# A change to a kernel

A Trainium2 kernel in raw Bass. Each change is traced through the code before it is run; then its result is given, and at the end why.

## The inputs

From the reference program:

~~~python
D_MODEL = 2048
BATCH = 1
SEQ = 512
DEPTH = 1
DEC_BATCH = 8
DEC_SEQ = 1
PAST_LEN = 4096
PAGE_SIZE = 128
GROUP_WIDTH = D_MODEL // 4
SSD_WIDTH = GROUP_WIDTH
SSD_HEAD_DIM = 64
SSD_HEADS = SSD_WIDTH // SSD_HEAD_DIM
SSD_GROUPS = 2
SSD_STATE = 64
SSD_CONV = 4
SSD_CHUNK = 128
XBC_WIDTH = SSD_WIDTH + 2 * SSD_GROUPS * SSD_STATE
S5_WIDTH = GROUP_WIDTH
S5_CH = 16
S5_GROUPS = S5_WIDTH // S5_CH
S5_STATE = 64
SC_WIDTH = GROUP_WIDTH
SC_CONV = 3
POOL_WIDTH = GROUP_WIDTH
POOL_WINDOWS = (2, 4, 8, 16)
POOL_GROUP = POOL_WIDTH // len(POOL_WINDOWS)
POOL_HIST = max(POOL_WINDOWS) - 1
N_MEM = 256
XA_HEADS = 4
XA_HEAD_DIM = D_MODEL // XA_HEADS
D_FF = 4 * D_MODEL
EPS = 1e-6
IN_SPLIT_SIZES = (SSD_WIDTH, XBC_WIDTH, SSD_HEADS, S5_WIDTH, SC_WIDTH, SC_WIDTH, SC_WIDTH, POOL_WIDTH)
IN_WIDTH = sum(IN_SPLIT_SIZES)
kernel_name = 'hymba_ssd_s5_conv_pool_step'
~~~

The reference program's inputs, by name, type and shape:

~~~text
x_prompt: float32 [1, 512, 2048]
x_sample: float32 [8, 1, 2048]
mem_prompt: float32 [1, 256, 2048]
state_ssd_conv: float32 [1, 8, 3, 768]
state_ssd: float32 [1, 8, 8, 64, 64]
state_s5_re: float32 [1, 8, 32, 64]
state_s5_im: float32 [1, 8, 32, 64]
state_sconv: float32 [1, 8, 2, 512]
state_pool: float32 [1, 8, 15, 512]
cache_mem_k: float32 [1, 8, 256, 4, 512]
cache_mem_v: float32 [1, 8, 256, 4, 512]
norm_mix_g: float32 [1, 2048]
w_in: float32 [1, 2048, 3848]
ssd_conv_w: float32 [1, 4, 768]
ssd_conv_b: float32 [1, 768]
ssd_dt_bias: float32 [1, 8]
ssd_a_log: float32 [1, 8]
ssd_d: float32 [1, 8]
s5_lam_re: float32 [1, 32, 64]
s5_lam_im: float32 [1, 32, 64]
s5_log_dt: float32 [1, 32]
s5_b_re: float32 [1, 32, 64, 16]
s5_b_im: float32 [1, 32, 64, 16]
s5_c_re: float32 [1, 32, 16, 64]
s5_c_im: float32 [1, 32, 16, 64]
s5_d: float32 [1, 512]
s5_w_glu: float32 [1, 512, 512]
s5_b_glu: float32 [1, 512]
sc_conv_w: float32 [1, 3, 512]
pool_w: float32 [1, 4, 128, 128]
pool_scale: float32 [1, 512]
mix_out_g: float32 [1, 2048]
w_out: float32 [1, 2048, 2048]
norm_xa_g: float32 [1, 2048]
norm_mem_g: float32 [1, 2048]
w_q: float32 [1, 2048, 2048]
w_k: float32 [1, 2048, 2048]
w_v: float32 [1, 2048, 2048]
w_o: float32 [1, 2048, 2048]
norm_mlp_g: float32 [1, 2048]
w_up: float32 [1, 2048, 8192]
w_down: float32 [1, 8192, 2048]
final_norm_g: float32 [2048]
~~~

## The kernel

This version passes the check below. Parts that the changes do not touch are left out, as marked.

~~~python
from contextlib import ExitStack
import numpy as np
import concourse.bass as bass
from concourse import mybir
from concourse.alu_op_type import AluOpType as ALU
F32 = mybir.dt.float32
F32R = mybir.dt.float32r
ACT = mybir.ActivationFunctionType
AX = mybir.AxisListType
P = 128
D = 2048
KT = D // P
SEQ = 512
NS = 8
TOK = SEQ + NS
HALF = TOK // 2
NMEM = 256
GW = 512
# ... lines 19 to 21 left out
NH = 8
HD = 64
CH = 128
NC = SEQ // CH
NST = 16
XAH = 4
XAD = D // XAH
SCALE = float(XAD) ** -0.5
POOL_W = (2, 4, 8, 16)
PH = 15
C_Z, C_XBC, C_DT, C_U5, C_B, C_C, C_HV, C_POOL = 0, 512, 1280, 1288, 1800, 2312, 2824, 3336
IN_W = 3848
# ... lines 34 to 36 left out
O_IN, O_KV, O_OUT, O_Q, O_O, O_MLP = 0, 30, 38, 54, 70, 86
PI2_A = 6.28125
PI2_B = float((np.float32(2 * np.pi - PI2_A).view(np.uint32) & np.uint32(0xFFFFE000)).view(np.float32))
# ... lines 40 to 46 stand in the diff
    c = np.zeros((P, 1264), np.float32)
    c[:, 0:128] = np.eye(P)
# ... lines 49 to 71 left out
        at = self.n[k]
# ... lines 73 to 83 left out
def build(nc, io, consts_ap, outs):
    xscr = nc.dram_tensor("xscr", [P, KT, TOK], F32, kind="Internal").ap()
    uscr = nc.dram_tensor("uscr", [IN_W, TOK], F32, kind="Internal").ap()
    zscr = nc.dram_tensor("zscr", [NS, GW], F32, kind="Internal").ap()
    bscr = nc.dram_tensor("bscr", [NS, 2, P], F32, kind="Internal").ap()
    dscr = nc.dram_tensor("dscr", [128], F32, kind="Internal").ap()
    yscr = nc.dram_tensor("yscr", [NS, NH, 64], F32, kind="Internal").ap()
    base = 1152
    R_H = base
    R_A = R_H + KT * TOK * 4
    R_B = R_A + 2 * KT * TOK * 4
    R_W = R_B + 2 * KT * TOK * 4
    R_S = R_W + 10 * 4096
    here = {"at": R_S}
    def at(name, shape, off, dt=F32):
        return nc.alloc_sbuf_tensor_at(name, shape, dt, offset=off)
# ... lines 100 to 108 left out
    with ctx:
        def sem(name):
            return ctx.enter_context(nc.semaphore(name))
# ... lines 112 to 114 left out
        LO = KT * TOK * 4
        xh = at("xh", [P, KT, TOK], R_A, F32R)
        xl = at("xl", [P, KT, TOK], R_A + LO, F32R)
# ... lines 118 to 129 left out
        whi = at("whi", [P, 4, 1024], R_W + 8192, F32R)
        wlo = at("wlo", [P, 4, 1024], R_W + 8192 + 16384, F32R)
        xnat = at("xnat", [P, 5, D], R_B)
        mnat = at("mnat", [P, 2, D], R_B + 40960)
        s5nat = at("s5nat", [NS, 2, D], R_H)
        cvnat = at("cvnat", [24, 768], R_H + 16640)
        scnat = at("scnat", [16, GW], R_H + 16640 + 3072)
        plnat = at("plnat", [NS * PH, GW], R_H + 16640 + 5120)
# ... lines 138 to 142 left out
        bexp = at("bexp", [P, 2, NST, 2, 16], R_B + 4096)
        cexp = at("cexp", [P, 2, 4, 2, 64], R_B + 8192)
# ... lines 145 to 152 left out
        BU = R_B + 32768
        rot = [at(f"rot{i}", [P, 5, SEQ], BU) for i in range(1)][0]
        tab = at("tab", [P, 2, 2, SEQ], BU + 10240)
        stg = at("stg", [P, 2, TOK], BU + 18432)
# ... lines 157 to 170 left out
        gm = at("gm", [P, 2, SEQ], BU)
        tm = at("tm", [P, 3, NC, NH], BU + 4096)
        decs = at("decs", [P, 4, NC], BU + 4480)
        r64 = at("r64", [P, 160], BU + 4544)
# ... lines 175 to 181 stand in the diff
        plw = at("plw", [P, GT, P], BU + 21184)
        hst = at("hst", [P, NC + 1, GW], BU + 8128)
        pst = at("pst", [P, 4, 64], BU + 18368)
        zt = at("zt", [P, 2, TOK], BU + 21440)
        wglu = at("wglu", [P, GT, GW], BU + 25600)
        hs = at("hs", [P, 32, 64], BU + 25600)
        AT = R_A + LO
        kNh = at("kNh", [P, 2, XAD], AT)
        kTh = at("kTh", [P, 4, NMEM], AT + 4096)
        vNh = at("vNh", [P, 2, XAD], AT + 8192)
# ... lines 192 to 195 left out
        idn = small("idn", [P, P])
        ones = small("ones", [P, P])
        causal = small("causal", [P, P])
        mks = small("mks", [P, 112])
# ... lines 200 to 206 left out
        ssq = small("ssq", [P, TOK])
        sqt = small("sqt", [P, TOK])
# ... lines 209 to 228 left out
        lin = ctx.enter_context(nc.psum_tensor("lin", [P, 4, 512], F32))
        aux = ctx.enter_context(nc.psum_tensor("aux", [P, 4, 512], F32))
# ... lines 231 to 239 left out
        s.mem_in = sem("mem_in")
        s.st_in = sem("st_in")
# ... lines 242 to 246 left out
        s.w_lo = sem("w_lo")
        s.pe_unit = sem("pe_unit")
        s.tile_free = sem("tile_free")
        s.x_tr = sem("x_tr")
        s.x_ev = sem("x_ev")
        s.split_hi = sem("split_hi")
        s.split_lo = sem("split_lo")
        s.sq_done = sem("sq_done")
        s.ss_done = sem("ss_done")
        s.stat_mm = sem("stat_mm")
        s.inv_done = sem("inv_done")
# ... lines 258 to 261 left out
        s.dt_ev = sem("dt_ev")
        s.st_tr = sem("st_tr")
        s.st_ev = sem("st_ev")
        s.s5_tr = sem("s5_tr")
        s.s5_ev = sem("s5_ev")
        s.mem_tr = sem("mem_tr")
        s.mem_hi = sem("mem_hi")
        s.mem_lo = sem("mem_lo")
        s.mem_sq = sem("mem_sq")
# ... lines 271 to 273 left out
        s.s5_ask = sem("s5_ask")
# ... lines 275 to 289 left out
        s.glu_y = sem("glu_y")
# ... lines 291 to 301 left out
        s.sel_in = sem("sel_in")
# ... lines 303 to 338 left out
        s.ss_st = sem("ss_st")
        s.ss_in = sem("ss_in")
        s.ss_s = sem("ss_s")
# ... lines 342 to 345 left out
        s.h_in = sem("h_in")
        s.kh_in = sem("kh_in")
        s.vh_in = sem("vh_in")
        s.kt_tr = sem("kt_tr")
# ... lines 350 to 356 left out
        s.pv = sem("pv")
        s.o_ev = sem("o_ev")
# ... lines 359 to 373 left out
        s.so_ev = sem("so_ev")
# ... lines 375 to 385 left out
        x_in = (s.x_in0, s.x_in1, s.x_in2, s.x_in3, s.x_in4)
        pj = (s.pj0, s.pj1)
        kv_out = (s.kv0, s.kv1)
# ... lines 389 to 401 left out
        def in_row(t):
            return C_U5 + P * t if t < 20 else P * (t - 20)
        ctx.enter_context(nc.allow_non_contiguous_dma(reason="small parameters and states"))
# ... lines 405 to 412 stand in the diff
                    sp.wait_ge(s.w_hi, 4 * T + (slot - 1))
                    sp.wait_ge(s.w_lo, 4 * T + (slot - 1))
                dst = raw[:, slot % 2, :].rearrange("p (k n) -> p k n", n=shape)
                sp.dma_start(dst, src).then_inc(raw_rdy[slot % 2], 16)
            def load_pair(T, w, col, k0=0, turned=0):
                load_slots(T, w, col, range(4), k0, turned)
            def load_slots(T, w, col, slots, k0=0, turned=0):
                for slot in slots:
                    load(T, slot, kp(w)[:, bass.ds(k0 + 8 * ((slot + turned) % 2), 8), bass.ds(col + P * (slot // 2), P)], P)
# ... lines 422 to 427 stand in the diff
            dma(cvb[:], io["ssd_conv_b"].rearrange("(k p) -> p k", p=P), s.par_in)
            for j in range(3):
                dma(scw[:, :, j], io["sc_conv_w"][j].rearrange("(k p) -> p k", p=P), s.par_in)
            for i, g in enumerate(("s5_d", "s5_b_glu", "pool_scale")):
# ... lines 432 to 437 left out
            for i, g in enumerate(("s5_lam_re", "s5_lam_im")):
                for hh in range(2):
                    dma(s5p[64 * hh:64 * hh + 64, 3 + i, :], io[g].rearrange("(i h) n -> h n i", h=2)[hh], s.par_in)
# ... lines 441 to 447 stand in the diff
                load_pair(p, io["w_in"], 256 * p + C_U5)
            with sp.Fori(0, 5) as p:
                load_pair(p + 10, io["w_in"], 256 * p)
            for m, w in enumerate(("w_v", "w_k")):
# ... lines 452 to 457 left out
            def load_piece(hd, i):
                n = 16 * hd + i
                kv, b = i // NS, i % NS
                if n >= 4:
                    j = n - 4
                    if (j % 16) < NS:
                        sp.wait_ge(s.ss_ev, NS * (j // 16) + j % 16 + 1)
                    else:
                        sp.wait_ge(s.spv, NS * (j // 16) + j % 16 - NS + 1)
                else:
                    sp.wait_ge(s.split_lo, 32 + 16)
                src = io["cache_k" if kv == 0 else "cache_v"][b].rearrange("(m p) n -> p m n", p=P)
                sp.dma_start(piece[:, n % 4, :, :], src[:, :, XAD * hd:XAD * hd + XAD]).then_inc(pc_in[n % 4], 16)
# ... lines 471 to 503 left out
            sp.wait_ge(s.out_st, 16 * N_OUT)
        @block.gpsimd
        def _(pool):
            step = Steps(pool, s.pool_own)
            def lo_unit(T, slot):
                pool.wait_ge(s.w_hi, 4 * T + slot + 1)
                pool.tensor_tensor(wlo[:, slot, :], raw[:, slot % 2, :], whi[:, slot, :].bitcast(F32),
                                   ALU.subtract).then_inc(s.w_lo, 1)
# ... lines 512 to 514 left out
            def table(st):
                if st == 0:
                    pool.wait_ge(s.s5_ev, 1)
                    pool.wait_ge(s.mem_lo, KT)
                if st >= 2:
                    pool.wait_ge(s.s5_h, st - 1)
                c, sn = (tab[:, st % 2, i, :].rearrange("p (m r) -> p m r", r=32) for i in range(2))
                t = ptmp[:, :].rearrange("p (m r) -> p m r", r=32)
                hc, hs = (ehi[:, i, st, :].unsqueeze(2).to_broadcast([P, 16, 32]) for i in range(2))
                lc, ls = (elo[:, i, st, :].unsqueeze(1).to_broadcast([P, 16, 32]) for i in range(2))
                step(pool.tensor_tensor(c, hc, lc, ALU.mult))
                step(pool.tensor_tensor(t, hs, ls, ALU.mult))
                step(pool.tensor_tensor(c, c, t, ALU.subtract))
# ... lines 528 to 540 stand in the diff
                lo_turn(T)
        @block.scalar
        def _(act):
            step = Steps(act, s.act_own)
            def hi_units(first, last, T0=T_KV):
                for g in range(first, last):
                    slot, n = g % 4, 4 * T0 + g
                    act.wait_ge(raw_rdy[slot % 2], 16 * (n // 2 + 1))
# ... lines 549 to 555 stand in the diff
                    act.activation(whi[:, slot, :], raw[:, slot % 2, :], ACT.Copy).then_inc(s.w_hi, 1)
            def dma(out, in_, sm):
                act.dma_start(out, in_).then_inc(sm, 16)
            dma(idn[:], consts_ap[:, 0:128], s.cst_in)
# ... lines 560 to 564 left out
            def split_tile(n, k, src, g):
                act.activation(mov[n // KT][:, k, :], src, ACT.Copy, scale=gains[:, g, k:k + 1]).then_inc(s.split_hi, 1)
                if n >= 1:
                    act.wait_ge(s.ss_done, n)
                act.activation(sqt[:], src, ACT.Square).then_inc(s.sq_done, 1)
# ... lines 570 to 579 stand in the diff
                act.wait_ge(s.inv_done, n + 1)
# ... lines 581 to 584 left out
            act.wait_ge(s.x_tr, KT)
# ... lines 586 to 590 left out
            act.wait_ge(s.ss_done, KT)
            act.wait_ge(s.split_lo, KT)
# ... lines 593 to 598 left out
            act.wait_ge(s.s5_ask, 1)
            act.activation(s5p[:, 5, :], s5p[:, 5, :], ACT.Exp).then_inc(s.s5_act, 1)
            act.wait_ge(s.s5_ask, 2)
            act.activation(s5p[:, 0, :], sm[:, 0, :], ACT.Exp).then_inc(s.s5_act, 1)
# ... lines 603 to 619 stand in the diff
                    dma(uscr[in_row(t):in_row(t) + P, :], stg[:, t % 2, :], pj[t % 2])
            def kv_store(b):
                act.wait_ge(s.tile_free, O_KV + b + 1)
# ... lines 623 to 629 stand in the diff
                    act.activation(dte[:, 1, :], dte[:, 1, :], ACT.Exp).then_inc(s.dt_act, 1)
                    act.activation(dtb[:, 2:3], dtb[:, 1:2], ACT.Exp).then_inc(s.dt_act, 1)
            for i in range(2):
                act.wait_ge(pj[i], 16 * 13)
# ... lines 634 to 648 left out
            for i in range(4):
# ... lines 650 to 655 stand in the diff
                               bias=dtw[:, 3, CH * c + CH - 1:CH * c + CH]).then_inc(s.dt_act, 1)
# ... lines 657 to 675 left out
            for j, rows in enumerate((sde[:, 0:8], dtw[:, 2, SEQ:TOK])):
                dma(dscr[64 * j:64 * j + 64].rearrange("(b h) -> h b", h=8), rows, s.ss_st)
            hi_units(13, 17)
            act.wait_ge(s.sc_done, 1)
# ... lines 680 to 695 stand in the diff
                    f, hd = n // NH, n % NH
                    g = hd // 4
                    dma(r64[64 * f + hd:64 * f + 64:NH, 32:160].rearrange("b (j n) -> b j n", j=2),
                        bscr[:, :, 64 * g:64 * g + 64], s.ss_in)
            for j in range(4):
                act.wait_ge(s.ea_mm, j + 1)
                if j >= 2:
                    act.wait_ge(s.cj_ev, j - 1)
# ... lines 704 to 709 stand in the diff
            for i in (2, 3):
# ... lines 711 to 721 left out
            def norm_squares(j, ready, count):
                act.wait_ge(ready, count)
                for i in range(4):
                    act.wait_ge(s.ss_done, KT + 4 * j + i)
                    act.activation(sqt[:], y[:, 4 * NORM_ORDER[j] + i, :], ACT.Square).then_inc(s.sq_done, 1)
# ... lines 727 to 781 left out
            kv_store(6)
# ... lines 783 to 795 stand in the diff
                    act.wait_ge(s.tile_free, t + (i + 1))
                    act.wait_ge(s.ss_done, n + i)
                    src = flat(h)[:, bass.ds(TOK * (m + i), TOK)]
                    act.activation(flat(mo)[:, bass.ds(TOK * (m + i), TOK)], src, ACT.Copy,
                                   scale=gains[:, g, bass.ds(m + i, 1)]).then_inc(s.split_hi, 1)
                    act.activation(sqt[:], src, ACT.Square).then_inc(s.sq_done, 1)
# ... lines 802 to 810 left out
            def store_states(part):
# ... lines 812 to 827 left out
                elif part == 2:
                    for i, n in enumerate(("s5_re", "s5_im")):
                        for hh in range(2):
                            for j in range(NS + 1):
                                dst = outs["p_" + n][:, :] if j == NS else outs["s_" + n][32 * j:32 * j + 32, :]
                                dma(dst.rearrange("(i h) n -> h n i", h=2)[hh], s5o[64 * hh:64 * hh + 64, i, :, j], s.out_st)
                else:
                    for j in range(10):
                        dst = outs["p_sconv"][j:j + 1, :] if j < 2 else outs["s_sconv"][2 * j - 3:2 * j - 2, :]
# ... lines 837 to 855 stand in the diff
                    n = 4 * hd + tt
                    if not last:
                        hi_units(W + tt, W + tt + 1, T_Q)
# ... lines 859 to 864 stand in the diff
                if not last:
                    hi_units(W + 4, W + 6, T_Q)
                act.wait_ge(s.sp_ask, hd + 1)
# ... lines 868 to 873 stand in the diff
            with act.Fori(0, 8) as p:
                hi_turn(p + (T_O + 1))
                residual_pair(2 * p, 2 * p + 3 * KT, 2 * p + O_O, mh, 4)
            root(6)
            def up_pair(c, p):
                hi_turn(16 * c + p + (T_MLP + 1))
                for i in range(2):
                    act.wait_ge(s.tile_free, 32 * c + 2 * p + (O_MLP + i + 1))
# ... lines 882 to 897 left out
            def last_pair(p):
                for i in range(2):
                    act.wait_ge(s.tile_free, 2 * p + (O_MLP + 32 * (N_CHUNK - 1) + 16 + i + 1))
                    act.wait_ge(s.ss_done, 2 * p + (4 * KT + i))
                    act.activation(sqt[:], flat(h)[:, bass.ds(TOK * (2 * p + i), TOK)], ACT.Square).then_inc(s.sq_done, 1)
# ... lines 903 to 918 left out
        def _(pe):
            step = Steps(pe, s.pe_own)
            def out_unit(T, i, half, t, hi, lo, ready, order):
                if half == 0 and not (isinstance(t, int) and t < 2):
                    pe.wait_ge(s.tile_free, t - 1)
                slot = 2 * i + half
                pe.wait_ge(s.w_lo, 4 * T + slot + 1)
                for n in range(8 * half, 8 * half + 8):
                    k = order[n]
                    if ready is not None and i == 0:
                        pe.wait_ge(ready[0], ready[1] + (n + 1))
                    wh = whi[:, slot, P * (k % 8):P * (k % 8) + P]
                    wl = wlo[:, slot, P * (k % 8):P * (k % 8) + P]
                    for part, (w, m) in enumerate(((wh, hi), (wh, lo), (wl, hi))):
                        for f in range(2):
                            mm = pe.matmul(lin[:, 2 * i + f, 0:HALF], w, m[:, k, HALF * f:HALF * f + HALF],
                                           start=(n == 0 and part == 0), stop=(n == KT - 1 and part == 2))
                mm.then_inc(s.pe_unit, 1)
            def out_tile(T, i, t, hi, lo, ready, order=range(KT)):
                for half in range(2):
                    out_unit(T, i, half, t, hi, lo, ready, order)
# ... lines 940 to 942 left out
            def statistics(n, count, bank):
                pe.wait_ge(s.ss_done, count)
                for f in range(2):
                    mm = pe.matmul(aux[:, bank + f, 0:HALF], ones[:], ssq[:, HALF * f:HALF * f + HALF],
# ... lines 947 to 966 stand in the diff
                    for f in range(2):
                        mm = pe.matmul(aux[0:NH, f, 0:HALF], w[:, kk, :], m[:, kk, HALF * f:HALF * f + HALF],
# ... lines 969 to 1004 stand in the diff
                    pe.wait_ge(s.mem_lo, KT)
                    pe.wait_ge(s.tile_free, 4)
# ... lines 1007 to 1022 left out
            def kv_units(first, last):
                for g in range(first, last):
                    b, u = g // 8, g % 8
                    if u == 0:
                        pe.wait_ge(s.tile_free, O_KV + b - 1)
                    slot = u % 4
                    pe.wait_ge(s.w_lo, 4 * T_KV + g + 1)
                    for j in range(2):
                        kk = 2 * u + j
                        wh, wl = whi[:, slot, 512 * j:512 * j + 512], wlo[:, slot, 512 * j:512 * j + 512]
                        for m in range(2):
                            for n, (a, w) in enumerate(((memh, wh), (meml, wh), (memh, wl))):
# ... lines 1035 to 1056 stand in the diff
                def prob_t(tt):
                    n = 4 * hd + tt
# ... lines 1059 to 1072 left out
                for tt in range(4):
                    if tt >= 1:
                        pe.wait_ge(s.p_exp, 4 * hd + tt)
                    for d in range(4):
                        mm = pe.matmul(aux[:, 2, 0:NMEM], q[:, f0 + d, P * tt:P * tt + P],
                                       kTh[:, d, :], start=(d == 0), stop=(d == 3))
                    mm.then_inc(s.sc2, 1)
# ... lines 1080 to 1085 stand in the diff
                pe.wait_ge(s.vh_in, 16 * hd + 16)
                for d in range(4):
# ... lines 1088 to 1090 left out
                    else:
                        pe.wait_ge(s.o_ev, k - 1)
# ... lines 1093 to 1095 left out
                    mm.then_inc(s.pv, 1)
# ... lines 1097 to 1103 left out
                for m in range(2):
# ... lines 1105 to 1110 stand in the diff
                    pe.wait_ge(pc_in[n % 4], 16 * (n // 4 + 1))
# ... lines 1112 to 1115 left out
                pe.wait_ge(s.po_ev, hd + 1)
# ... lines 1117 to 1123 stand in the diff
                        s5_out(st - 1)
# ... lines 1125 to 1138 stand in the diff
                    for k in range(4):
# ... lines 1140 to 1146 stand in the diff
                for j, row in enumerate((2, 5, 3)):
                    mm = pe.transpose(aux[:, 0, 32 * c + 8 * j:32 * c + 8 * j + 8],
                                      dtw[:, row, CH * c:CH * c + CH], idn[0:NH, 0:NH])
# ... lines 1150 to 1161 left out
            pe.wait_ge(s.sel_in, 16)
            for j in range(4):
# ... lines 1164 to 1169 left out
                pe.matmul(aux[:, 2 + j % 2, :], selG[:, j, :], dtw[:, 3, 0:SEQ], start=True, stop=True).then_inc(s.ea_mm, 1)
# ... lines 1171 to 1209 left out
            pe.wait_ge(s.inv_done, 4)
# ... lines 1211 to 1229 left out
            pe.wait_ge(s.g_pre, 8)
# ... lines 1231 to 1239 stand in the diff
            out_tile(T_Q, 0, O_Q, ah, al, (s.split_lo, 2 * KT))
# ... lines 1241 to 1246 stand in the diff
            with pe.Fori(1, 8) as p:
                pair(p + T_O, 2 * p + O_O, oh, ol)
            out_tile(T_MLP, 0, O_MLP, mh, ml, (s.split_lo, 3 * KT))
# ... lines 1250 to 1261 left out
            for k in range(KT):
# ... lines 1263 to 1268 left out
                pe.transpose(aux[0:NS, b + 1, 0:P], h[:, k, SEQ:TOK], idn[:]).then_inc(s.f_tr, 1)
        @block.vector
        def _(v):
# ... lines 1272 to 1283 left out
            def add_square(n, first):
                v.wait_ge(s.sq_done, n + 1)
                if first:
                    cp(ssq[:], sqt[:], s.ss_done)
                else:
                    tt(ssq[:], ssq[:], sqt[:], ALU.add, s.ss_done)
# ... lines 1290 to 1294 left out
            for k in range(KT + 1):
                if k < KT:
                    v.wait_ge(s.x_tr, k + 1)
                    cp(xT[:, k, 0:SEQ], aux[:, 2 * (k % 2), :])
                    cp(xT[:, k, SEQ:TOK], aux[:, 2 * (k % 2) + 1, 0:NS], s.x_ev)
                if k >= 1:
# ... lines 1301 to 1307 stand in the diff
            v.wait_ge(s.r_ready, 1)
            def evict_u(t):
                v.wait_ge(s.pe_unit, 2 * t + 2)
                if t < 4:
                    out = u5[:, t, :]
                else:
                    if t >= 6:
                        v.wait_ge(pj[t % 2], 16 * ((t - 4) // 2))
                    out = stg[:, t % 2, :]
                tt(halves(out), lin_tile(t % 2), halves(rB[:]), ALU.mult, s.tile_free)
            evict_u(0)
            evict_u(1)
# ... lines 1320 to 1358 left out
            for (x1, x2, op), out in (((fr, fi, ALU.subtract), 0), ((fi, fr, ALU.add), 1)):
# ... lines 1360 to 1362 left out
                for hh in range(2):
                    ts(bexp[:, out, :, hh, :], btmp[:, 0, :, :], mks[:, 2 + hh:3 + hh])
            for c in range(2):
# ... lines 1366 to 1371 stand in the diff
                for k in range(steps):
                    n = 1 << k
                    c = ang[:, 2, k0 + k, :].unsqueeze(2).to_broadcast([P, NST, n])
# ... lines 1375 to 1381 left out
                    tt(t, i, c, ALU.mult)
# ... lines 1383 to 1390 stand in the diff
            cp(plS[:].rearrange("p a b -> p (a b)"), aux[:, 0, 208:240])
            cp(h0[:].rearrange("p c a b -> p (c a b)"), aux[:, 1, 0:256], s.st_ev)
            v.wait_ge(s.s5_tr, 1)
# ... lines 1394 to 1440 left out
            def evict_kv(b):
                v.wait_ge(s.pe_unit, 4 * (T_KV + 2 * b) + 8)
                if b >= 2:
                    v.wait_ge(kv_out[b % 2], 16 * (b // 2))
# ... lines 1445 to 1450 left out
            def softplus():
# ... lines 1452 to 1460 left out
                    ts(dt, dt, 1.0 / k, None, ALU.add)
# ... lines 1462 to 1468 stand in the diff
                        s5_y(st // 4 - 1)
# ... lines 1470 to 1523 left out
            src = aux[:, 0, 0:128].rearrange("p (c j h) -> p c j h", c=NC, j=4)
# ... lines 1525 to 1537 left out
            def pool_rows(i, w):
# ... lines 1539 to 1543 left out
                src, dst = u, a
                for d in range(i + 1):
                    sh, lo = 1 << d, PH - (w - (2 << d))
                    tt(dst[:, lo:n], src[:, lo:n], src[:, lo - sh:n - sh], ALU.add)
                    src, dst = dst, (b if dst is a else a)
# ... lines 1549 to 1612 left out
            v.wait_ge(s.ss_in, 16 * 22)
            v.wait_ge(s.ss_s, 16 * 2)
# ... lines 1615 to 1656 left out
            v.wait_ge(s.ps_tr, 1)
# ... lines 1658 to 1664 stand in the diff
                    w = bass.ds(TOK * (m + i), TOK)
                    ht = flat(h)[:, w]
                    tt(halves(ht), lin_tile(i), halves(ht), ALU.add, s.tile_free)
# ... lines 1668 to 1671 left out
                    if n is not None:
                        v.wait_ge(s.sq_done, (4 * KT if lo is None else 0) + n + (i + 1))
# ... lines 1674 to 1682 left out
            def evict_q(t):
                v.wait_ge(s.pe_unit, 4 * T_Q + 2 * t + 2)
# ... lines 1685 to 1694 left out
            for hd in range(XAH):
                last = hd == XAH - 1
                v.wait_ge(s.kt_tr, hd + 1)
                cp(kTh[:].rearrange("p (a d) m -> p a (d m)", a=2), aux[:, 0:2, :], s.kt_ev)
                for t4 in range(4):
# ... lines 1700 to 1721 left out
                    if n >= 4:
                        v.wait_ge(s.pv, 4 * hd)
# ... lines 1724 to 1730 left out
                for d in range(4):
                    k = 4 * hd + d
                    v.wait_ge(s.pv, k + 1)
# ... lines 1734 to 1804 left out
_OUT = [
# ... lines 1806 to 1814 left out
def kernel(**inputs):
# ... lines 1816 to 1818 left out
    arrays, io = {}, {}
    for name, shape in _IN.items():
        a = np.ascontiguousarray(inputs[name]).reshape(shape)
        arrays["in_" + name] = a
        io[_SHORT.get(name, name)] = nc.dram_tensor("in_" + name, shape, mybir.dt.from_np(a.dtype), kind="ExternalInput").ap()
    arrays["consts"] = constants()
    cst = nc.dram_tensor("consts", arrays["consts"].shape, F32, kind="ExternalInput").ap()
    outs = {n: nc.dram_tensor("out_" + n, shape, F32, kind="ExternalOutput").ap() for n, shape, _ in _OUT}
# ... lines 1827 to 1829 left out
~~~

## The check

Each version is built for the chip and then run in the instruction-level simulator with its race detector on. The run must end, and the outputs must be finite and agree with the reference within bounds. A version can fail by a data race, a semaphore race, a deadlock, NaN or inf, wrong values, a read of memory that it has not written, or a refusal by the build. The simulator fills memory that was never written with NaN and refuses most reads of bytes that still belong to an earlier tile.

## Change 1, to the kernel above

~~~diff
--- before.py
+++ after.py
@@ -40,7 +40,7 @@
 PI2_C = float(2 * np.pi - PI2_A - PI2_B)
 ROUND = 12582912.0
 PI_IN = 3.1415925
-S5_AT = [13 * st // 4 for st in range(16)]
+S5_AT = [4 + 3 * st for st in range(16)]
 NORM_ORDER = (1, 2, 3, 0)
 OUT_ORDER = (*range(8, 16), *range(4, 8), *range(0, 4))
 def constants():
@@ -175,7 +175,7 @@
         s64 = at("s64", [P, 2], BU + 5184)
         y64 = at("y64", [P, 32], BU + 5216)
         zs = at("zs", [P, 4, NS], BU + 5408)
-        selG = at("selG", [8, 4, P], BU + 6080)
+        selG = at("selG", [8, 4, P], BU + 23296)
         pu = at("pu", [P, 2, PH + TOK + 1], BU + 8320)
         pt = at("pt", [P, 2, PH + TOK + 1], BU + 12608)
         pt2 = at("pt2", [P, 2, PH + TOK + 1], BU + 16896)
@@ -405,8 +405,10 @@
         block = ctx.enter_context(nc.Block())
         @block.sync
         def _(sp):
-            for i in range(4):
-                sp.dma_start(xnat[:, i, :], io["x_prompt"][P * i:P * i + P, :]).then_inc(x_in[i], 16)
+            def load_tokens(c):
+                sp.dma_start(xnat[:, 0:4, 512 * c:512 * c + 512],
+                             io["x_prompt"].rearrange("(t p) n -> p t n", p=P)[:, :, 512 * c:512 * c + 512]).then_inc(x_in[c], 16)
+            load_tokens(0)
             sp.dma_start(xnat[0:NS, 4, :], io["x_sample"]).then_inc(x_in[4], 16)
             def load(T, slot, src, shape):
                 if not (isinstance(T, int) and T == 0 and slot < 2):
@@ -422,6 +424,10 @@
             def dma(out, in_, sm):
                 sp.dma_start(out, in_).then_inc(sm, 16)
             load_slots(0, io["w_in"], C_U5, (0, 1))
+            load_tokens(1)
+            load_slots(0, io["w_in"], C_U5, (2, 3))
+            load_tokens(2)
+            load_tokens(3)
             dma(dwt[:], kp(io["w_in"])[:, :, C_DT:C_DT + NH], s.par_in)
             for j in range(4):
                 dma(cvw[:, :, j], io["ssd_conv_w"][j].rearrange("(k p) -> p k", p=P), s.par_in)
@@ -441,7 +447,6 @@
             for hh in range(2):
                 dma(s5p[64 * hh:64 * hh + 64, 5, :],
                     io["s5_log_dt"].rearrange("(a i h) -> a h i", a=1, h=2)[:, hh, :].to_broadcast([64, NST]), s.par_in)
-            load_slots(0, io["w_in"], C_U5, (2, 3))
             for i in range(2):
                 sp.dma_start(mnat[:, i, :], io["mem"][P * i:P * i + P, :]).then_inc(s.mem_in, 16)
             with sp.Fori(1, 10) as p:
@@ -528,13 +533,20 @@
                 step(pool.tensor_tensor(sn, hs, lc, ALU.mult))
                 step(pool.tensor_tensor(t, hc, ls, ALU.mult))
                 step(pool.tensor_tensor(sn, sn, t, ALU.add), s.tab_rdy)
-            for T in range(2):
+            step(pool.memset(ssq[:], 0.0))
+            lo_unit(0, 0)
+            lo_unit(0, 1)
+            for k in range(KT):
+                pool.wait_ge(s.sq_done, k + 1)
+                step(pool.tensor_tensor(ssq[:], ssq[:], sqt[:], ALU.add), s.ss_done)
+                if k < 2:
+                    lo_unit(0, 2 + k)
+            for T in range(1, 4):
                 lo_turn(T)
             table(0)
-            for n in range(52):
+            table(1)
+            for n in range(8, 52):
                 lo_unit(2 + n // 4, n % 4)
-                if n == 1:
-                    table(1)
                 if n - 4 in S5_AT and S5_AT.index(n - 4) + 2 < NST:
                     table(S5_AT.index(n - 4) + 2)
             with pool.Fori(T_KV, T_END) as T:
@@ -549,7 +561,9 @@
                     act.wait_ge(s.pe_unit, n - 3)
                     act.activation(whi[:, slot, :], raw[:, slot % 2, :], ACT.Copy).then_inc(s.w_hi, 1)
             def hi_turn(T):
-                for slot in range(4):
+                hi_slots(T, range(4))
+            def hi_slots(T, slots):
+                for slot in slots:
                     act.wait_ge(raw_rdy[slot % 2], 32 * T + 16 * (slot // 2 + 1))
                     if not (isinstance(T, int) and T == 0):
                         act.wait_ge(s.pe_unit, 4 * T + (slot - 3))
@@ -570,10 +584,10 @@
             mov = {0: xh}
             act.wait_ge(s.gain_in, 16 * 6)
             for k in range(KT):
+                if k < 3:
+                    hi_slots(0, (k + 1,) if k else (0, 1))
                 act.wait_ge(s.x_ev, k + 1)
                 split_tile(k, k, xT[:, k, :], 0)
-                if k == 7:
-                    hi_turn(0)
             act.wait_ge(s.x_ev, KT)
             dma(xscr, xT[:], s.xs_st)
             def root(n):
@@ -603,17 +617,18 @@
             act.wait_ge(s.s5_ask, 3)
             act.activation(ang[:, 1, :, :], ang[:, 0, :, :], ACT.Sin).then_inc(s.s5_act, 1)
             act.activation(ang[:, 2, :, :], ang[:, 0, :, :], ACT.Sin, scale=0.5).then_inc(s.s5_act, 1)
+            hi_turn(2)
             act.wait_ge(s.mem_in, 32)
             for i in range(2):
                 step(act.activation(xnat[:, 4, :], mnat[:, i, :], ACT.Square, accum_out=rmem[:, i:i + 1]), s.mem_sq)
             act.wait_ge(s.mem_inv, 1)
             act.activation(rmem[:, 2:4], rmem[:, 2:4], ACT.Sqrt).then_inc(s.mem_r, 1)
+            hi_turn(3)
             act.wait_ge(s.s5_ev, 1)
             for k in range(KT):
                 act.wait_ge(s.mem_tr, k + 1)
                 act.activation(memh[:, k, :], aux[:, k % 2, 0:NMEM], ACT.Copy,
                                scale=gains[:, 3, k:k + 1]).then_inc(s.mem_hi, 1)
-            hi_turn(2)
             def store_u(T):
                 for t in (2 * T, 2 * T + 1):
                     act.wait_ge(s.tile_free, t + 1)
@@ -623,7 +638,8 @@
                 dst = outs["p_mem_v" if b < 4 else "p_mem_k"].rearrange("(m p) n -> p m n", p=P)
                 dma(dst[:, :, 512 * (b % 4):512 * (b % 4) + 512], kvst[:, b % 2, :, :], kv_out[b % 2])
             for T in range(3, T_KV + 1):
-                hi_turn(T)
+                if T > 3:
+                    hi_turn(T)
                 store_u(T - 1)
                 if T == 5:
                     act.wait_ge(s.dt_ask, 1)
@@ -650,6 +666,7 @@
                 act.activation(y[:, 4 + i, :], y[:, 4 + i, :], ACT.Gelu_apprx_tanh).then_inc(s.glu_act, 1)
             act.wait_ge(s.s5_fin, 1)
             dma(wglu[:], kp(io["s5_w_glu"]), s.glu_in)
+            dma(selG[:], consts_ap[0:8, 512:1024].rearrange("k (j m) -> k j m", j=4), s.sel_in)
             act.wait_ge(s.dt_ask, 2)
             for c in range(NC):
                 act.activation(dtw[:, 4, CH * c:CH * c + CH], dtw[:, 3, CH * c:CH * c + CH], ACT.Exp, scale=-1.0,
@@ -680,16 +697,6 @@
             load_short(2)
             act.wait_ge(s.sc_done, 2)
             load_short(3)
-            kv_store(0)
-            act.wait_ge(s.glu_y, 1)
-            dma(selG[:], consts_ap[0:8, 512:1024].rearrange("k (j m) -> k j m", j=4), s.sel_in)
-            act.wait_ge(s.ss_st, 16 * 8)
-            for f in range(2):
-                rows = slice(64 * f, 64 * f + 64)
-                dma(hs[rows, :, :], io["state_ssd"].rearrange("b h (p n) -> (b h) p n", n=64)[:, 32 * f:32 * f + 32, :], s.ss_s)
-                dma(r64[rows, 0:32], zscr.rearrange("b (h p) -> (b h) p", h=NH)[:, 32 * f:32 * f + 32], s.ss_in)
-                for j in range(2):
-                    dma(s64[rows, j:j + 1], dscr[64 * j:64 * j + 64].rearrange("(p a) -> p a", a=1), s.ss_in)
             hi_units(17, 18)
             def load_rows(first, last):
                 for n in range(first, last):
@@ -704,6 +711,15 @@
                 act.activation(gm[:, j % 2, :], aux[:, 2 + j % 2, :], ACT.Exp).then_inc(s.ea_act, 1)
                 if j >= 1:
                     hi_units(17 + j, 18 + j)
+            kv_store(0)
+            act.wait_ge(s.glu_y, 1)
+            act.wait_ge(s.ss_st, 16 * 8)
+            for f in range(2):
+                rows = slice(64 * f, 64 * f + 64)
+                dma(hs[rows, :, :], io["state_ssd"].rearrange("b h (p n) -> (b h) p n", n=64)[:, 32 * f:32 * f + 32, :], s.ss_s)
+                dma(r64[rows, 0:32], zscr.rearrange("b (h p) -> (b h) p", h=NH)[:, 32 * f:32 * f + 32], s.ss_in)
+                for j in range(2):
+                    dma(s64[rows, j:j + 1], dscr[64 * j:64 * j + 64].rearrange("(p a) -> p a", a=1), s.ss_in)
             hi_units(21, 23)
             kv_store(1)
             load_rows(0, 5)
@@ -783,13 +799,17 @@
             kv_store(7)
             for i in range(2):
                 act.wait_ge(kv_out[i], 16 * 4)
+            act.wait_ge(s.split_lo, KT + 8)
+            dma(h[:, 8:16, :], xscr[:, 8:16, :], s.h_in)
             for i in range(4):
                 act.wait_ge(s.mixn, 12 + i + 1)
                 mix_hi(i)
+            act.wait_ge(s.split_lo, KT + 12)
+            dma(h[:, 4:8, :], xscr[:, 4:8, :], s.h_in)
             act.wait_ge(s.ps_ev, 1)
             dma(outs["p_ssd"].rearrange("(i q) n -> q i n", q=P), pst[:], s.ss_out)
             act.wait_ge(s.split_lo, 2 * KT)
-            dma(h[:], xscr, s.h_in)
+            dma(h[:, 0:4, :], xscr[:, 0:4, :], s.h_in)
             act.wait_ge(s.ss_out, 16 * 3)
             def residual_pair(m, n, t, mo, g):
                 for i in range(2):
@@ -837,19 +857,16 @@
                         dma(dst.rearrange("a (k p) -> p k a", p=P), scn[:, :, j:j + 1], s.out_st)
                     for b in range(NS):
                         dma(outs["s_sconv"][2 * b:2 * b + 1, :], io["state_sconv"][2 * b + 1:2 * b + 2, :], s.out_st)
+            def load_keys(hd):
+                dma(kNh[:], outs["p_mem_k"].rearrange("(m p) n -> p m n", p=P)[:, :, XAD * hd:XAD * hd + XAD], s.kh_in)
+            def load_values(hd):
+                dma(vNh[:], outs["p_mem_v"].rearrange("(m p) n -> p m n", p=P)[:, :, XAD * hd:XAD * hd + XAD], s.vh_in)
+            act.wait_ge(s.tile_free, O_Q)
+            load_keys(0)
+            load_values(0)
             for hd in range(XAH):
                 last = hd == XAH - 1
                 W = 8 * hd + 12
-                if hd >= 1:
-                    act.wait_ge(s.so_ev, hd)
-                if hd == 0:
-                    act.wait_ge(s.tile_free, O_Q)
-                for k_or_v, (dst, got) in enumerate(((kNh, s.kh_in), (vNh, s.vh_in))):
-                    src = outs["p_mem_v" if k_or_v else "p_mem_k"].rearrange("(m p) n -> p m n", p=P)
-                    if hd == 0 and k_or_v == 0:
-                        for i in range(2):
-                            act.wait_ge(kv_out[i], 16 * 4)
-                    dma(dst[:], src[:, :, XAD * hd:XAD * hd + XAD], got)
                 if last:
                     act.wait_ge(s.pe_unit, 4 * T_O)
                 for tt in range(4):
@@ -859,6 +876,9 @@
                     act.wait_ge(s.p_ask, n + 1)
                     act.activation(pr[:], aux[:, 2, 0:NMEM], ACT.Exp, scale=SCALE,
                                    bias=smx[:, 1:2], accum_out=smx[:, 2:3]).then_inc(s.p_exp, 1)
+                    if tt == 0 and not last:
+                        act.wait_ge(s.kt_tr, hd + 1)
+                        load_keys(hd + 1)
                     if last:
                         o_hi(3 * tt, 3 * tt + 3)
                 store_states(hd)
@@ -868,6 +888,8 @@
                 act.activation(prs[:], aux[0:NS, 2, 0:NMEM], ACT.Exp, scale=SCALE, bias=smx[0:NS, 5:6],
                                accum_out=smx[0:NS, 6:7]).then_inc(s.sp_exp, 1)
                 if not last:
+                    act.wait_ge(s.pv, 4 * hd + 4)
+                    load_values(hd + 1)
                     hi_units(W + 6, W + 8, T_Q)
             act.wait_ge(s.so_ev, XAH)
             o_hi(12, KT)
@@ -947,20 +969,38 @@
                                    start=True, stop=True)
                 mm.then_inc(s.stat_mm, 1)
             pe.wait_ge(s.cst_in, 16)
-            for x in x_in:
-                pe.wait_ge(x, 16)
-            for k in range(KT):
-                if k >= 2:
-                    pe.wait_ge(s.x_ev, k - 1)
-                b = 2 * (k % 2)
-                for i in range(4):
-                    pe.transpose(aux[:, b, P * i:P * i + P], xnat[:, i, P * k:P * k + P], idn[:])
-                pe.transpose(aux[:, b + 1, 0:NS], xnat[0:NS, 4, P * k:P * k + P], idn[0:NS, 0:NS]).then_inc(s.x_tr, 1)
-            out_tile(0, 0, 0, xh, xl, (s.split_lo, 0))
-            pe.wait_ge(s.x_ev, KT)
+            pe.wait_ge(x_in[4], 16)
+            for k in range(KT + 2):
+                if k < KT:
+                    if k % 4 == 0:
+                        pe.wait_ge(x_in[k // 4], 16)
+                    if k >= 2:
+                        pe.wait_ge(s.x_ev, k - 1)
+                    b = 2 * (k % 2)
+                    for i in range(4):
+                        pe.transpose(aux[:, b, P * i:P * i + P], xnat[:, i, P * k:P * k + P], idn[:])
+                    pe.transpose(aux[:, b + 1, 0:NS], xnat[0:NS, 4, P * k:P * k + P], idn[0:NS, 0:NS]).then_inc(s.x_tr, 1)
+                kk = k - 2
+                if kk == 0:
+                    pe.wait_ge(s.w_lo, 3)
+                if kk == 8:
+                    pe.wait_ge(s.w_lo, 4)
+                if kk >= 0:
+                    pe.wait_ge(s.split_lo, kk + 1)
+                    for i in range(2):
+                        slot = 2 * i + kk // 8
+                        wh = whi[:, slot, P * (kk % 8):P * (kk % 8) + P]
+                        wl = wlo[:, slot, P * (kk % 8):P * (kk % 8) + P]
+                        for part, (w, m) in enumerate(((wh, xh), (wh, xl), (wl, xh))):
+                            for f in range(2):
+                                mm = pe.matmul(lin[:, 2 * i + f, 0:HALF], w, m[:, kk, HALF * f:HALF * f + HALF],
+                                               start=(kk == 0 and part == 0), stop=(kk == KT - 1 and part == 2))
+                        if kk == 7 and i == 0:
+                            mm.then_inc(s.pe_unit, 1)
+                        if kk == 15:
+                            mm.then_inc(s.pe_unit, i + 1)
             pe.wait_ge(s.cst2_in, 48)
             statistics(0, KT, 2)
-            out_tile(0, 1, 1, xh, xl, None)
             pe.wait_ge(s.dt_lo, 1)
             for kk in range(KT):
                 for n, (w, m) in enumerate(((dwh, xh), (dwh, xl), (dwl, xh))):
@@ -969,36 +1009,6 @@
                                        start=(kk == 0 and n == 0), stop=(kk == KT - 1 and n == 2))
             mm.then_inc(s.dt_mm, 1)
             pair(1, 2, xh, xl)
-            pe.wait_ge(s.st_in, 80)
-            pe.wait_ge(s.dt_ev, 1)
-            for i in range(6):
-                pe.transpose(aux[:, 0, 24 * i:24 * i + 24], cvnat[:, P * i:P * i + P], idn[0:24, 0:24])
-            for i in range(4):
-                pe.transpose(aux[:, 0, 144 + 16 * i:160 + 16 * i], scnat[:, P * i:P * i + P], idn[0:16, 0:16])
-            for i in range(4):
-                pe.matmul(aux[:, 0, 208 + 8 * i:216 + 8 * i], plnat[:, P * i:P * i + P],
-                          mks[0:NS * PH, 16 + 8 * i:24 + 8 * i], start=True, stop=True)
-            for c in range(2):
-                for st in range(NST):
-                    mm = pe.transpose(aux[:, 1, 128 * c + 8 * st:128 * c + 8 * st + 8],
-                                      s5nat[:, c, P * st:P * st + P], idn[0:NS, 0:NS])
-            mm.then_inc(s.st_tr, 1)
-            pe.wait_ge(s.s5_ask, 4)
-            pe.wait_ge(s.inv_done, 1)
-            pe.wait_ge(s.st_ev, 1)
-            for c in range(2):
-                for f in range(4):
-                    pe.transpose(aux[:, 2 + c, P * f:P * f + P], bexp[:, c, 4 * f:4 * f + 4, :, :].rearrange("p a b c -> p (a b c)"), idn[:])
-                    mm = pe.transpose(aux[:, c, P * f:P * f + P], cexp[:, c, f, :, :].rearrange("p a b -> p (a b)"), idn[:])
-            mm.then_inc(s.s5_tr, 1)
-            pe.wait_ge(s.mem_in, 32)
-            pe.wait_ge(s.s5_ev, 1)
-            for k in range(KT):
-                if k >= 2:
-                    pe.wait_ge(s.mem_lo, k - 1)
-                for i in range(2):
-                    mm = pe.transpose(aux[:, k % 2, P * i:P * i + P], mnat[:, i, P * k:P * k + P], idn[:])
-                mm.then_inc(s.mem_tr, 1)
             def s5_in(st):
                 f, r = st // 4, 32 * (st % 4)
                 if st == 0:
@@ -1035,22 +1045,23 @@
                                 mm = pe.matmul(lin[:, 2 * (b % 2) + m, :], a[:, kk, P * m:P * m + P], w,
                                                start=(kk == 0 and n == 0), stop=(kk == KT - 1 and n == 2))
                     mm.then_inc(s.pe_unit, 1)
+            def keys(hd):
+                pe.wait_ge(s.kh_in, 16 * hd + 16)
+                if hd == 0:
+                    pe.wait_ge(s.inv_done, 6)
+                else:
+                    pe.wait_ge(s.o_ev, 4 * hd)
+                for d in range(4):
+                    for m in range(2):
+                        mm = pe.transpose(aux[:, d // 2, NMEM * (d % 2) + P * m:NMEM * (d % 2) + P * m + P],
+                                          kNh[:, m, P * d:P * d + P], idn[:])
+                mm.then_inc(s.kt_tr, 1)
             def attention(hd):
                 f0 = 4 * hd
                 def unit(w):
                     if hd < XAH - 1:
                         out_unit(T_Q + 2 * hd + 2 + w // 4, w // 2 % 2, w % 2, O_Q + 4 * hd + 4 + w // 2,
                                  ah, al, None, range(KT))
-                pe.wait_ge(s.kh_in, 16 * hd + 16)
-                if hd == 0:
-                    pe.wait_ge(s.inv_done, 6)
-                else:
-                    pe.wait_ge(s.so_ev, hd)
-                for d in range(4):
-                    for m in range(2):
-                        mm = pe.transpose(aux[:, d // 2, NMEM * (d % 2) + P * m:NMEM * (d % 2) + P * m + P],
-                                          kNh[:, m, P * d:P * d + P], idn[:])
-                mm.then_inc(s.kt_tr, 1)
                 unit(0)
                 pe.wait_ge(s.kt_ev, hd + 1)
                 pe.wait_ge(s.tile_free, O_Q + 4 * hd + 4)
@@ -1080,6 +1091,8 @@
                     for b in (2 * tt, 2 * tt + 1):
                         query_rows(b)
                     unit(1 + tt)
+                    if tt == 0 and hd >= 1:
+                        pe.wait_ge(s.so_ev, hd)
                     prob_t(tt)
                 unit(5)
                 pe.wait_ge(s.pt_ev, 4 * hd + 4)
@@ -1105,6 +1118,8 @@
                     mm = pe.transpose(aux[:, 3, 256 + 8 * m:264 + 8 * m], prs[:, P * m:P * m + P], idn[0:NS, 0:NS])
                 mm.then_inc(s.sp_tb, 1)
                 unit(7)
+                if hd < XAH - 1:
+                    keys(hd + 1)
                 pe.wait_ge(s.sp_tev, hd + 1)
                 for b in range(NS):
                     n = 16 * hd + 8 + b
@@ -1117,7 +1132,41 @@
                 for d in range(4):
                     mm = pe.transpose(aux[:, 3, 288 + 8 * d:296 + 8 * d], po[:, P * d:P * d + P], idn[0:NS, 0:NS])
                 mm.then_inc(s.so_tr, 1)
-            for n in range(52):
+            def w_in_unit(n):
+                out_unit(2 + n // 4, n // 2 % 2, n % 2, 4 + n // 2, xh, xl, None, range(KT))
+            for n in range(4):
+                w_in_unit(n)
+            pe.wait_ge(s.st_in, 80)
+            pe.wait_ge(s.dt_ev, 1)
+            for i in range(6):
+                pe.transpose(aux[:, 0, 24 * i:24 * i + 24], cvnat[:, P * i:P * i + P], idn[0:24, 0:24])
+            for i in range(4):
+                pe.transpose(aux[:, 0, 144 + 16 * i:160 + 16 * i], scnat[:, P * i:P * i + P], idn[0:16, 0:16])
+            for i in range(4):
+                pe.matmul(aux[:, 0, 208 + 8 * i:216 + 8 * i], plnat[:, P * i:P * i + P],
+                          mks[0:NS * PH, 16 + 8 * i:24 + 8 * i], start=True, stop=True)
+            for c in range(2):
+                for st in range(NST):
+                    mm = pe.transpose(aux[:, 1, 128 * c + 8 * st:128 * c + 8 * st + 8],
+                                      s5nat[:, c, P * st:P * st + P], idn[0:NS, 0:NS])
+            mm.then_inc(s.st_tr, 1)
+            pe.wait_ge(s.s5_ask, 4)
+            pe.wait_ge(s.inv_done, 1)
+            pe.wait_ge(s.st_ev, 1)
+            for c in range(2):
+                for f in range(4):
+                    pe.transpose(aux[:, 2 + c, P * f:P * f + P], bexp[:, c, 4 * f:4 * f + 4, :, :].rearrange("p a b c -> p (a b c)"), idn[:])
+                    mm = pe.transpose(aux[:, c, P * f:P * f + P], cexp[:, c, f, :, :].rearrange("p a b -> p (a b)"), idn[:])
+            mm.then_inc(s.s5_tr, 1)
+            pe.wait_ge(s.mem_in, 32)
+            pe.wait_ge(s.s5_ev, 1)
+            for k in range(KT):
+                if k >= 2:
+                    pe.wait_ge(s.mem_lo, k - 1)
+                for i in range(2):
+                    mm = pe.transpose(aux[:, k % 2, P * i:P * i + P], mnat[:, i, P * k:P * k + P], idn[:])
+                mm.then_inc(s.mem_tr, 1)
+            for n in range(4, 52):
                 if n in S5_AT:
                     st = S5_AT.index(n)
                     if st > 0:
@@ -1125,14 +1174,14 @@
                         if st % 4 == 0:
                             pe.wait_ge(s.s5_y, st // 4)
                     s5_in(st)
-                out_unit(2 + n // 4, n // 2 % 2, n % 2, 4 + n // 2, xh, xl, None, range(KT))
+                w_in_unit(n)
             s5_out(NST - 1)
-            kv_units(0, 4)
+            kv_units(0, 6)
             pe.wait_ge(s.glu_act, 4)
             pe.wait_ge(s.glu_in, 16)
             for i in range(4):
                 if i == 2:
-                    kv_units(4, 6)
+                    kv_units(6, 7)
                 if i >= 2:
                     pe.wait_ge(s.glu_sig, i - 1)
                 for f in range(2):
@@ -1140,7 +1189,7 @@
                         mm = pe.matmul(aux[:, 2 * (i % 2) + f, 0:HALF], wglu[:, k, P * i:P * i + P],
                                        y[:, 4 + k, HALF * f:HALF * f + HALF], start=(k == 0), stop=(k == 3))
                 mm.then_inc(s.glu_mm, 1)
-            kv_units(6, 14)
+            kv_units(7, 14)
             pe.wait_ge(s.glu_sig, 4)
             pe.wait_ge(s.dt_done, 1)
             for c in range(NC):
@@ -1231,9 +1280,9 @@
             for i in range(4):
                 mm = pe.transpose(aux[:, 0, P * i:P * i + P], hst[:, NC, P * i:P * i + P], idn[:])
             mm.then_inc(s.ps_tr, 1)
-            kv_units(62, 64)
             pe.wait_ge(s.y_ev, 4)
             statistics(4, KT + 16, 2)
+            kv_units(62, 64)
             pair(T_OUT, O_OUT, mixh, mixl, (s.split_lo, KT), OUT_ORDER)
             with pe.Fori(1, 8) as p:
                 pair(p + T_OUT, 2 * p + O_OUT, mixh, mixl, None, OUT_ORDER)
@@ -1241,6 +1290,7 @@
             statistics(5, 3 * KT, 2)
             out_tile(T_Q, 1, O_Q + 1, ah, al, None)
             pair(T_Q + 1, O_Q + 2, ah, al)
+            keys(0)
             for hd in range(XAH):
                 attention(hd)
             pair(T_O, O_O, oh, ol, (s.oh_lo, 0))
@@ -1301,7 +1351,7 @@
                     v.wait_ge(s.split_hi, k)
                     stt(xl[:, k - 1, :], xT[:, k - 1, :], gains[:, 0, k - 1:k], xh[:, k - 1, :].bitcast(F32),
                         ALU.mult, ALU.subtract, s.split_lo)
-                    add_square(k - 1, k == 1)
+            step.n[s.ss_done] = KT
             inverse(0, D, 2)
             v.wait_ge(s.dt_hi, 1)
             tt(dwl[:], dwt[:], dwh[:].bitcast(F32), ALU.subtract, s.dt_lo)
@@ -1366,6 +1416,8 @@
                 for hh in range(2):
                     ts(cexp[:, c, :, hh, :], cnat[:, c, :, :], mks[:, hh:hh + 1], -1.0 if c else 1.0,
                        ALU.mult, ALU.mult, s.s5_ask if (c, hh) == (1, 1) else None)
+            evict_u(2)
+            evict_u(3)
             def doubling(tabl, k0, steps):
                 step(v.memset(tabl[:, 0, :, 0:1], 1.0))
                 step(v.memset(tabl[:, 1, :, 0:1], 0.0))
@@ -1383,8 +1435,8 @@
                     tt(tabl[:, 1, :, n:2 * n], tabl[:, 1, :, n:2 * n], t, ALU.add)
             doubling(elo, 0, 5)
             doubling(ehi, 5, 4)
-            evict_u(2)
-            evict_u(3)
+            evict_u(4)
+            evict_u(5)
             v.wait_ge(s.st_tr, 1)
             cp(convS[:].rearrange("p a b -> p (a b)"), aux[:, 0, 0:144])
             cp(scS[:].rearrange("p a b -> p (a b)"), aux[:, 0, 144:208])
@@ -1462,7 +1514,7 @@
                 tt(dt, dt, z, ALU.mult)
                 ts(dtr[:], dtr[:], 0.0, None, ALU.max)
                 stt(dtr[:], dt, 2.0, dtr[:], ALU.mult, ALU.add)
-            for n in range(52):
+            for n in range(4, 52):
                 if n in S5_AT:
                     st = S5_AT.index(n)
                     if st > 0 and st % 4 == 0:
@@ -1658,7 +1710,7 @@
             for g in range(2):
                 for i in (2 * g, 2 * g + 1):
                     cp(pst[:, i, :], aux[:, 0, P * i + 64 * g:P * i + 64 * g + 64], s.ps_ev if i == 3 else None)
-            v.wait_ge(s.h_in, 16)
+            v.wait_ge(s.h_in, 48)
             def residual_pair(T, m, n, lo, g):
                 for i in range(2):
                     v.wait_ge(s.pe_unit, 4 * T + (2 * i + 2))
~~~

### Trace

1. Hunks in order.
- `S5_AT` becomes 4, 7, …, 49.
- `selG` moves to `BU + 23296`.
- SP loads `xnat` by column blocks on `x_in[c]`; slots 2, 3 of turn 0 move ahead of the parameter loads.
- Pool takes the first 16 `ssq` adds (`ss_done`), runs turns 1 to 3, then `table(0)`, `table(1)`, and loops from 8.
- Act: `hi_slots` sits inside the split loop; `hi_turn(2)` and `hi_turn(3)` move earlier; the `selG` load moves earlier; `kv_store(0)`, `hs`, `r64`, `s64` move later; `h` loads in three parts; key and value loads are prefetched.
- PE: first pair fused with the transposes (`lin` 0 to 3, `pe_unit`); state, `bexp`, `cexp`, `mnat` transposes move behind four `w_in_unit`; `keys` split out; `kv_units` regrouped; `statistics(4, …)` earlier.
- DVE: `step.n[s.ss_done] = KT`; `evict_u(2)` to `evict_u(5)` earlier; loop from 4; `h_in` 48.

2. Do the `pe_unit` counts of the fused pair fit their waiters? The increments are +1 at kk=7, i=0 (value 1), +1 at kk=15, i=0 (2), and +2 at kk=15, i=1 (4).
- `hi_turn(1)` slot 0 waits 1; slot 0 is read only by i=0, kk 0 to 7.
- Slot 1 waits 2, its last reader. Slots 2 and 3 wait 3 and 4, both met by the final increment.
- `evict_u(0)` waits 2 and reads banks 0, 1 while PE writes 2, 3. `evict_u(1)` waits 4.
The counts agree.

3. Is there a start-up cycle? PE transposes k=0, 1, 2, then waits `w_lo` 3. Pool gives 3 after `sq_done` 1 and `w_hi` 3. Act gives `sq_done` 1 after `x_ev` 1, then copies slot 2 once `raw_rdy[0]` is 32. SP issues that load after `w_hi` 1 and `w_lo` 1, which need no PE work. At kk=8, `w_lo` 4 needs `sq_done` 2 and `w_hi` 4, both reachable from `x_ev` 2. Block c covers columns 512c to 512c+511, that is k = 4c to 4c+3, matching `x_in[k // 4]`. The lines loading `gains` are left out. No printed cycle.

4. `ssq` on Pool: both operands are SBUF, so the engine is legal. The memset writes it before the first add. `split_tile` waits `ss_done` n before rewriting `sqt`. DVE's first increment follows `sq_done` 17, behind `act.wait_ge(s.ss_done, KT + 4 * j + i)`, so the two engines' increments cannot mix. The body of `Steps` is left out.

5. Do the early turns block? `hi_turn(2)` waits `pe_unit` 5 to 8, which need `tile_free` 1 and 2 from `evict_u(0)`, `evict_u(1)`. `w_in_unit(0..3)` (tiles 4, 5) needs `tile_free` 3 and 4 from `evict_u(2)`, `evict_u(3)`, and `w_lo` 9 to 12 from `hi_turn(2)`. `evict_u(4)`, `evict_u(5)` wait `pe_unit` 10 and 12, reached before `st_tr`. `hi_turn(3)` waits 9 to 12. The chain advances.

6. What do `evict_u(4)` and `evict_u(5)` write? For t ≥ 4, `out = stg[:, t % 2, :]`.
- `stg` starts at R_B + 32768 + 18432 = R_B + 51200 and holds 2 × 520 × 4 = 4160 bytes, ending at 55360.
- `mnat` starts at R_B + 40960 and holds 2 × 2048 × 4 = 16384 bytes, ending at 57344. `mnat[:, 1, :]` starts at 49152.
- So `stg` covers columns 512 to 1551 of `mnat[:, 1, :]` on all 128 partitions.
`table(0)` respects a similar overlap: `tab` lies at 43008 and Pool waits `s.mem_lo, KT`. Before the change PE wrote tile 4 only after all `mnat` transposes, so its eviction came after them. Now the two evictions stand ahead of `v.wait_ge(s.st_tr, 1)`.

7. Is that write ordered against the other users of `mnat`? `evict_u(4)` waits only `pe_unit` 10; the `pj` wait starts at t=6. Tracing back: `w_in_unit(1)` waits `w_lo` 10, which waits `w_hi` 10, which is slot 1 of `hi_turn(2)`.
- Act: `hi_turn(2)` now stands before `act.wait_ge(s.mem_in, 32)` and before the `Square` reading `mnat[:, 1, :]`. The chain leaves Act too early to cover either.
- PE: `pe.wait_ge(s.mem_in, 32)` now comes after the four `w_in_unit`.
- SP: the `mnat` loads are issued before the turn 1 and 2 loads, on another semaphore. The Trainium skill, "DMA: Bandwidth & Descriptors", states that a semaphore increment lands only after every earlier write from that SDMA engine; all these loads have 128 partitions outermost and use 16 engines, so the `raw_rdy` waits of turns 1 and 2 cover the `mnat` loads.
The DVE line that waits on `mem_sq` is left out, in an unknown position. On the printed lines the DVE write to `stg` is unordered against the Act read of the same bytes.

8. What do the `mnat` transposes read? They follow `pe.wait_ge(s.s5_ev, 1)`. They also follow `pe.wait_ge(s.st_ev, 1)`, which DVE raises after `evict_u(5)`. For i=1, k=4 (columns 512 to 639) through k=12 (1536 to 1551), PE reads bytes that DVE has overwritten under the name `stg`. `memh`, and with it the keys and values, are damaged. This fault comes later than the write in step 7.

9. Table indices: Pool tests `n - 4 in S5_AT` from n=8 (st 0, `table(2)`) to n=47 (st 13, `table(15)`). `table(1)` follows the waits of `table(0)`. The last `s5_in` is at n=49 < 52, and no entry is below 4. All 16 are covered.

10. `selG` spans BU + 23296 to 25344 on partitions 0 to 7. It clears `plw` (ending at 23232 if GT is 4) and `wglu` (25600), but lies inside `zt` (21440 to 25600). The lines that write `zt` are left out, so this remains open, and it is later than step 7.

11. `h` loads: the waits `split_lo` 24, 28, 32 follow `OUT_ORDER` (8 to 15, 4 to 7, 0 to 3). Three DMAs give 48, which DVE awaits in full.

12. Attention: `load_keys(hd + 1)` waits `kt_tr` hd+1, the last printed read of `kNh`. `load_values(hd + 1)` waits `pv` 4hd+4. The removed `kv_out` wait already stands after `kv_store(7)`. `keys(hd + 1)` writes `aux` 0, 1 after `o_ev` 4hd+4; other users of those banks are left out. The `so_ev` wait now guards the first `prob_t`.

13. Weighing. The version cannot pass, because `stg` overwrites live `mnat` (steps 6 and 8). The first event is the write in `evict_u(4)`, which no printed wait orders against the Act `Square`, so the race detector should report it there. If an unprinted `mem_sq` wait precedes that eviction, the failure would instead surface as wrong values. The forecast is a data race.

Verdict before the run: it fails with a data race (chance of passing: 4 in 100).

### Result

The version failed with a data race.

~~~text
RaceCondition: Single-core race (core 0)
WRITE(stg_91) without proper synchronization with prior op READ(mnat_69) which is Activation instruction #72, but this WRITE is only synchronized with Activation instructions through #68.
Prior Instruction I-1502 : ACT Activation wait:S[mem_sq]>=1 out=[dt.float32@xnat_68_set+8192:[[10240, 128], [1, 2048]], dt.float32@rmem_155_set+1:[[8, 128], [1, 1]]] in=[dt.float32@mnat_69_set+2048:[[4096, 128], [1, 2048]], 0, 1, 0] func=ActivationFunctionType.Square  update:S[mem_sq]++1
Current Instruction I-12208 : DVE TensorTensor wait:S[pe_unit]>=10 out=[dt.float32@stg_91_set:[[1040, 128], [1, 520]]] in=[dt.float32@lin_set:[[2048, 128], [512, 2], [1, 260]], dt.float32@rB_140_set:[[520, 128], [1, 520]]] op=AluOpType.mult  update:S[tile_free]++1
Prior Instruction Traceback:
  File
~~~

## Trying a fix

Step 7 found this: `evict_u(4)` writes `stg_91` after `pe_unit` 10, unordered against ACT instruction #72, the `Square` reading `mnat_69` from element 2048; DVE is synchronized only through #68. Both early evictions must follow the memory transposes, so they move to the end of DVE's preparation.

~~~diff
--- before.py
+++ after.py
@@ -1436,6 +1436,4 @@
             doubling(elo, 0, 5)
             doubling(ehi, 5, 4)
-            evict_u(4)
-            evict_u(5)
             v.wait_ge(s.st_tr, 1)
             cp(convS[:].rearrange("p a b -> p (a b)"), aux[:, 0, 0:144])
@@ -1515,4 +1513,6 @@
                 ts(dtr[:], dtr[:], 0.0, None, ALU.max)
                 stt(dtr[:], dt, 2.0, dtr[:], ALU.mult, ALU.add)
+            evict_u(4)
+            evict_u(5)
             for n in range(4, 52):
                 if n in S5_AT:
~~~

DVE's left-out memory split likely stands before the loop and waits for `mem_hi` 16, which follows the `Square` and all `mnat` transposes. PE needs `tile_free` 5 only at `w_in_unit(4)`, and Act's `hi_turn(3)` needs only `pe_unit` 12, so no new cycle appears. The `tile_free` order stays. The main risk is a fault hidden until now: `selG` inside `zt`, the later state loads, or the `aux` banks of `keys`. A pass is somewhat likelier than not. Chance of passing: 70 in 100.

The patched version passed the check.

The run confirms that, with both evictions moved, the whole check passes; no chip ran the patched version. The forecast guessed where the left-out memory split stands; the pass agrees but does not show those lines. The patch cures the fault. It gives up the early `evict_u(4)` and `evict_u(5)`, while the four `w_in_unit` calls stay ahead of the transposes. No printed line calls for another mend.

## Why change 1 failed

By the Trainium skill, "Trainium Architecture — The Big Picture", engines synchronize only through semaphores, so bytes with two names need a wait chain from every earlier read or write of them by another engine or its DMAs to the new writer. Before the change, tile 4 was computed after the `mnat` transposes, and `hi_turn(2)` stood after the squares. A chip would be harmed: by the code, `evict_u(5)` precedes `st_ev`, so the transposes can read overwritten `mnat` (not run).

The trace in hindsight. Steps 6 and 7 decided it: the byte overlap, and the wait chain that leaves Activation before the `Square`.

The message settles the doubt of steps 7 and 13: no unprinted `mem_sq` wait orders the eviction after that read. It reports the `Square`, not the `mnat` load. Step 10 rested on left-out `zt` lines, step 4 on the left-out `Steps` body, and step 12 on left-out bank users. The patched version keeps those lines, so the simulator accepts them. The wrong values of step 8 were not seen in a run, since the race stopped it first.

To carry over. When an eviction or copy moves earlier in a kernel with hand-placed SBUF offsets, work out the byte range of its destination and list every other name on those bytes. Then follow its wait chain back to see whether it still passes the last reads and writes under those names, loads by DMA included.
